# A change to a kernel

A Trainium2 kernel in Tile. Each change is traced through the code before it is run; then its result is given, and at the end why.

## The inputs

From the reference program:

~~~python
D_MODEL = 1024
BATCH = 1
SEQ = 512
DEPTH = 2
N_HEADS = 8
N_KV_HEADS = 2
HEAD_DIM = 64
GQA_GROUP = N_HEADS // N_KV_HEADS
ATTN_WIDTH = N_HEADS * HEAD_DIM
KV_WIDTH = N_KV_HEADS * HEAD_DIM
WINDOW = 128
BLOCK = 128
ROPE_THETA = 500000.0
ROT_DIM = HEAD_DIM // 4
POOL_SIZES = (2, 4, 8, 16)
POOL_WIDTH = D_MODEL // 2
POOL_GROUP = POOL_WIDTH // len(POOL_SIZES)
N_BRANCHES = 2
IN_WIDTH = ATTN_WIDTH + 2 * KV_WIDTH + POOL_WIDTH + N_BRANCHES * D_MODEL
D_FF = 2816
EPS = 1e-6
kernel_name = "hybrid_swa_pool_macaron_encoder"
_drawn_inputs = setup_inputs
def setup_inputs(seed: int = 0) -> dict:
    key = jax.random.key(seed)
    ks = jax.random.split(key, 22)
    L = DEPTH
    return {
        "x": jax.random.normal(ks[0], (BATCH, SEQ, D_MODEL), jnp.float32),
        "ffn1_norm": _gain(ks[1], (L, D_MODEL)),
        "ffn1_w1": _w(ks[2], (L, D_MODEL, D_FF), D_MODEL),
        "ffn1_w3": _w(ks[3], (L, D_MODEL, D_FF), D_MODEL),
        "ffn1_w2": _w(ks[4], (L, D_FF, D_MODEL), D_FF),
        "mix_norm": _gain(ks[5], (L, D_MODEL)),
        "w_in": _w(ks[6], (L, D_MODEL, IN_WIDTH), D_MODEL),
        "b_gate": 0.02 * jax.random.normal(ks[7], (L, N_BRANCHES * D_MODEL), jnp.float32),
        "attn_sink": 0.5 * jax.random.normal(ks[8], (L, N_HEADS), jnp.float32),
        "pool_w": _w(ks[9], (L, len(POOL_SIZES), POOL_GROUP, POOL_GROUP), POOL_GROUP),
        "pool_scale": _gain(ks[10], (L, POOL_WIDTH)),
        "w_branch_attn": _w(ks[11], (L, ATTN_WIDTH, D_MODEL), ATTN_WIDTH),
        "w_branch_pool": _w(ks[12], (L, POOL_WIDTH, D_MODEL), POOL_WIDTH),
        "w_out": _w(ks[13], (L, D_MODEL, D_MODEL), D_MODEL),
        "ffn2_norm": _gain(ks[14], (L, D_MODEL)),
        "ffn2_w1": _w(ks[15], (L, D_MODEL, D_FF), D_MODEL),
        "ffn2_w3": _w(ks[16], (L, D_MODEL, D_FF), D_MODEL),
        "ffn2_w2": _w(ks[17], (L, D_FF, D_MODEL), D_FF),
        "final_norm": _gain(ks[18], (D_MODEL,)),
    }
def setup_inputs(seed=0):
    import zlib
    import numpy as np
    out = dict(_drawn_inputs(seed))
    spreads = {}
    factors = {'b_gate': 8.0, 'attn_sink': 25.66}
    for name, (base, spread) in spreads.items():
        noise = np.random.default_rng([zlib.crc32(name.encode()), seed]).standard_normal(out[name].shape)
        drawn = base * np.exp(spread * noise) if base else spread * noise
        out[name] = __import__('jax').numpy.asarray(drawn.astype(out[name].dtype))
    for name, factor in factors.items():
        out[name] = (out[name] * factor).astype(out[name].dtype)
    return out
~~~

## The kernel

This version passes the check below. Lines that stand in the diff are not repeated here, as marked.

~~~python
from contextlib import ExitStack
import numpy as np
import concourse.bass as bass
import concourse.tile as tile
from concourse import mybir
from concourse._compat import with_exitstack
F32 = mybir.dt.float32
F32R = mybir.dt.float32r
AF = mybir.ActivationFunctionType
ALU = mybir.AluOpType
AX = mybir.AxisListType
PSUM = bass.MemoryType.PSUM
P = 128
D = 1024
S = 512
DEPTH = 2
KD = D // P
NT = S // P
H = 8
HD = 64
KVH = 2
GRP = H // KVH
AW = H * HD
KVW = KVH * HD
PW = D // 2
PG = 4
POOLS = (2, 4, 8, 16)
DFF = 2816
KF = DFF // P
ROT = HD // 4
HALF = ROT // 2
WINDOW = 128
# ... lines 33 to 42 stand in the diff
_COLS = {}
def _layout():
    _COLS["g1", 0] = (0, KD)
    _COLS["ident"] = (KD, P)
    at = KD + P
    for l in range(DEPTH):
        for name, n in (("g1", KD), ("gm", KD), ("g2", KD), ("bg", 2 * KD), ("ps", PG), ("sk", H)):
            if (name, l) not in _COLS:
                _COLS[name, l] = (at, n)
                at += n
    for name, n in (("cos", NT * HALF), ("sin", NT * HALF), ("ic", PG * 2 * HALF), ("mask", 3 * P)):
        _COLS[name] = (at, n)
        at += n
    return at
NCOLS = _layout()
@with_exitstack
def encoder_kernel(ctx, tc, x, vec, gfin, w1a, w3a, w2a, w_in, pool_w, w_ba, w_bp, w_out, w1b, w3b, w2b, out):
# ... lines 60 to 66 stand in the diff
    pp = ctx.enter_context(tc.tile_pool(name="pp", bufs=8, space=PSUM))
    counter = [0]
    def uniq(s):
        counter[0] += 1
# ... lines 71 to 78 stand in the diff
        return ap.bitcast(F32)
    vt = cst.tile([P, NCOLS], F32, name="vt")
    first = KD + P
    nc.scalar.dma_start(out=vt[:, :first], in_=vec[:, :first])
    ones = cst.tile([P, P], F32R, name="ones")
    nc.vector.memset(f(ones), 1.0)
    warm = sm.tile([P, 1], F32, tag="warm", name="warm", bufs=1)
    nc.scalar.activation(warm, f(ones)[:, :1], AF.Sigmoid)
    identr = cst.tile([P, P], F32R, name="identr")
    def col(key, i=0, n=1):
        at = _COLS[key][0] + i
        return vt[:, at : at + n]
    ident = col("ident", 0, P)
    blank = tmp(F32R)
    nc.gpsimd.memset(f(blank), 0.0)
    idle = bank()
    for _ in range(WARM):
        nc.tensor.matmul(idle, lhsT=ones, rhs=blank, start=True, stop=True)
    nsk = cst.tile([P, DEPTH * H], F32, name="nsk")
    def tables():
        nc.scalar.dma_start(out=vt[:, first:], in_=vec[:, first:])
# ... lines 100 to 145 stand in the diff
    def ksteps(k0, k1, step=KC):
        return [(k, min(step, k1 - k)) for k in range(k0, k1, step)]
# ... lines 148 to 156 stand in the diff
                        piece(wsrc(w3, k, n, 0, 256))
# ... lines 158 to 170 stand in the diff
    C_KV, C_P, C_GA, C_GB = AW, AW + 2 * KVW, AW + 2 * KVW + PW, AW + 2 * KVW + PW + D
    for l in range(DEPTH):
        plan_ffn(w1a[l], w3a[l], w2a[l], l == 0, False)
        wi = w_in[l]
        for k, n in ksteps(0, KD, 2):
            piece(wsrc(wi, k, n, 0, 512))
        plan_pair(wi, C_KV)
        for c in range(2):
            plan_pair(wi, C_P + 256 * c)
        for c in range(4):
            plan_pair(wi, C_GA + 256 * c)
            if c == 3:
                piece([(0, P, (PG, P), pool_w[l].rearrange("g c d -> c g d"))])
        for c in range(4):
            if c == 0:
                for e in range(ATT_GB):
                    plan_pair(wi, C_GB + 256 * e)
            if c >= ATT_GB:
                plan_pair(wi, C_GB + 256 * c)
            piece(wsrc(w_bp[l], 0, 4, 256 * c, 256))
            rows = w_ba[l].rearrange("(g r d) c -> g d r c", g=KVH, r=GRP)
            piece([(g * HD, (g + 1) * HD, (GRP, 256), rows[g][:, :, 256 * c : 256 * (c + 1)]) for g in range(KVH)])
        for c in range(4):
            plan_pair(w_out[l], 256 * c)
        plan_ffn(w1b[l], w3b[l], w2b[l], False, l == DEPTH - 1)
    def mm3(ps, lh, ll, rh, rl, start, stop):
        nc.tensor.matmul(ps, lhsT=lh, rhs=rh, start=start, stop=False)
        nc.tensor.matmul(ps, lhsT=lh, rhs=rl, start=False, stop=False)
        nc.tensor.matmul(ps, lhsT=ll, rhs=rh, start=False, stop=stop)
    def pair(us, k0=0, k1=KD, between=None):
        ps = [bank(), bank()]
        for k, n in ksteps(k0, k1):
            wh, wl = weights()
            for j in range(n):
                if between is not None:
                    between()
                uh, ul = us[k + j - k0]
                for t in range(2):
                    c = slice(t * P, (t + 1) * P)
                    first, last = k + j == k0, k + j == k1 - 1
                    mm3(ps[t], wh[:, j, c], wl[:, j, c], uh, ul, first, last)
        return ps
# ... lines 213 to 225 stand in the diff
    class Norm:
        def __init__(self):
            self.acc = None
        def add(self, src, eng=None):
            if self.acc is None:
                self.acc = sm.tile([P, 512], F32, tag="acc", name=uniq("acc"), bufs=1)
                nc.scalar.activation(self.acc, src, AF.Square)
            else:
                sq = tmp()
                nc.scalar.activation(sq, src, AF.Square)
                (eng or nc.vector).tensor_tensor(out=self.acc, in0=self.acc, in1=sq, op=ALU.add)
        def split(self):
            self.h, self.l = tmp(F32R), tmp(F32R)
            split_sb(self.acc, self.h, self.l)
        def root(self, r, total, n):
            v, s, t = tmp()[:, :n], tmp()[:, :n], tmp()[:, :n]
            nc.vector.tensor_scalar(v, total, 1.0 / D, EPS, ALU.mult, ALU.add)
            nc.scalar.activation(s, v, AF.Sqrt)
            nc.vector.reciprocal(out=r, in_=s)
            nc.vector.tensor_tensor(out=t, in0=r, in1=r, op=ALU.mult)
            nc.vector.tensor_tensor(out=t, in0=t, in1=v, op=ALU.mult)
            nc.vector.tensor_scalar(t, t, -0.5, 1.5, ALU.mult, ALU.add)
            nc.vector.tensor_tensor(out=r, in0=r, in1=t, op=ALU.mult)
        def rows(self):
            ps = bank()
            nc.tensor.matmul(ps, lhsT=ones, rhs=self.h, start=True, stop=False)
            nc.tensor.matmul(ps, lhsT=ones, rhs=self.l, start=False, stop=True)
            r = sm.tile([P, 512], F32, tag="rrow", name=uniq("rrow"), bufs=1)
            self.root(r, ps, 512)
            return r
        def cols(self):
            ps = bank()
            for t in range(NT):
                c = slice(t * P, (t + 1) * P)
                nc.tensor.matmul(ps[:, 2 * t : 2 * t + 2], lhsT=self.h[:, c], rhs=ones[:, :2], start=True, stop=False)
                nc.tensor.matmul(ps[:, 2 * t : 2 * t + 2], lhsT=self.l[:, c], rhs=ones[:, :2], start=False, stop=True)
            r = sm.tile([P, NT], F32, tag="rcol", name=uniq("rcol"), bufs=2)
            self.root(r, ps[:, : 2 * NT].rearrange("p (t e) -> p t e", e=2)[:, :, 0], NT)
            return r
    xs = []
    for k in range(KD):
# ... lines 267 to 275 stand in the diff
        for k, n in ksteps(0, KD, 2):
# ... lines 277 to 283 stand in the diff
                uh, ul = us[k + j]
                for b in range(2):
                    for t in range(2):
                        c = slice(t * P, (t + 1) * P)
                        mm3(ps[b][t], w[b][0][:, j, c], w[b][1][:, j, c], uh, ul, k + j == 0, k + j == KD - 1)
        return us, norm, ps
    def residual(k, ps, scale, gain):
        if scale == 1.0:
            nc.vector.tensor_tensor(out=xs[k], in0=ps, in1=xs[k], op=ALU.add)
        else:
            nc.vector.scalar_tensor_tensor(out=xs[k], in0=ps, scalar=scale, in1=xs[k], op0=ALU.mult, op1=ALU.add)
        if gain is not None:
            u = gained(xs[k], col(gain, k))
# ... lines 297 to 303 stand in the diff
            ta = []
            for t in range(2):
                a = tmp()
                nc.vector.tensor_tensor(out=a, in0=p[t], in1=r, op=ALU.mult)
                s = tmp()
                nc.scalar.activation(s, a, AF.Sigmoid)
                nc.vector.tensor_tensor(out=a, in0=a, in1=s, op=ALU.mult)
                nc.vector.tensor_tensor(out=a, in0=a, in1=r, op=ALU.mult)
                ta.append(a)
            return ta
        def gated(p, ta, gs):
# ... lines 315 to 347 stand in the diff
        for e in range(2):
# ... lines 349 to 361 stand in the diff
        ps = [[bank() for _ in range(NT)] for _ in range(2)]
        for e in range(2):
            for k, n in ksteps(f0, f1 - KC, 2):
                wh, wl = weights()
                for j in range(n):
                    gh, gl = gs[k + j - f0]
                    for t in range(NT):
                        c = slice(t * P, (t + 1) * P)
                        mm3(ps[e][t], gh[:, c], gl[:, c], wh[:, j, :], wl[:, j, :], k + j == f0, False)
        tail = []
        for e in range(2):
            tail.append([w for _ in ksteps(f1 - KC, f1, 2) for w in weights()])
        for t in range(NT):
            c = slice(t * P, (t + 1) * P)
            ss = sm.tile([P, 2], F32, tag="ss", name=uniq("ss"))
            for e in range(2):
                for k in range(KC):
                    gh, gl = gs[f1 - KC + k - f0]
                    mm3(ps[e][t], gh[:, c], gl[:, c], *tail[e][k], False, k == KC - 1)
                v = xn[t][e]
                nc.vector.scalar_tensor_tensor(out=v, in0=ps[e][t], scalar=0.5, in1=v, op0=ALU.mult, op1=ALU.add)
                sq = tmp()
                nc.scalar.activation(sq, v, AF.Square, accum_out=ss[:, e : e + 1])
                nc.vector.tensor_tensor(out=v, in0=v, in1=gf[e], op=ALU.mult)
            tot, r = (sm.tile([P, 1], F32, tag=n, name=uniq(n)) for n in ("tot", "rf"))
            nc.vector.tensor_tensor(out=tot, in0=ss[:, 0:1], in1=ss[:, 1:2], op=ALU.add)
            Norm().root(r, tot, 1)
            nc.vector.tensor_scalar(xn[t][0], xn[t][0], r, None, ALU.mult)
            nc.sync.dma_start(out=out[c, :512], in_=xn[t][0])
            nc.scalar.activation(xn[t][1], xn[t][1], AF.Copy, scale=r)
            nc.scalar.dma_start(out=out[c, 512:], in_=xn[t][1])
    def mixer(l, us, norm, gain):
        norm.split()
        pq = [bank() for _ in range(NT)]
        for k, n in ksteps(0, KD, 2):
            wh, wl = weights()
            for j in range(n):
                uh, ul = us[k + j]
                for t in range(NT):
                    c = slice(t * P, (t + 1) * P)
                    first, last = k + j == 0, k + j == KD - 1
                    mm3(pq[t], uh[:, c], ul[:, c], wh[:, j, :], wl[:, j, :], first, last)
# ... lines 404 to 410 stand in the diff
            t1, t2 = view[:, :, :HALF], view[:, :, HALF:ROT]
            m = [sm.tile([P, 8, HALF], F32, tag="rope", name=uniq("rope"), bufs=8)[:, :n, :] for _ in range(4)]
            for o, a, b in ((m[0], t1, c), (m[1], t2, s), (m[2], t2, c), (m[3], t1, s)):
                nc.vector.tensor_tensor(out=o, in0=a, in1=b, op=ALU.mult)
            nc.vector.tensor_tensor(out=t1, in0=m[0], in1=m[1], op=ALU.subtract)
            nc.vector.tensor_tensor(out=t2, in0=m[2], in1=m[3], op=ALU.add)
        qs = [[], []]
        for t in range(NT):
# ... lines 419 to 425 stand in the diff
                nc.vector.tensor_tensor(out=v[:, :, 1, :], in0=src, in1=f(v[:, :, 0, :]), op=ALU.subtract)
                qs[g].append(q)
        pk = [bank() for _ in range(NT)]
        for k, n in ksteps(0, KD):
            wh, wl = weights()
            for j in range(n):
                uh, ul = us[k + j]
                for t in range(NT):
# ... lines 434 to 441 stand in the diff
            for g in range(KVH):
                src = pk[t][:, P + g * HD : P + (g + 1) * HD]
                hi, lo = (vs[g][:, t * P + e * HD : t * P + (e + 1) * HD] for e in (g, 1 - g))
                nc.scalar.activation(hi, src, AF.Copy, scale=rc[:, t : t + 1])
                nc.vector.scalar_tensor_tensor(
                    out=lo, in0=src, scalar=rc[:, t : t + 1], in1=f(hi), op0=ALU.mult, op1=ALU.subtract
                )
        ks = []
        for t in range(NT):
# ... lines 451 to 457 stand in the diff
            for u in range(2):
                nc.vector.tensor_tensor(out=v[:, :, 1, u, :], in0=kv, in1=f(v[:, :, 0, u, :]), op=ALU.subtract)
            ks.append(q)
        pls, wins = [], []
        def finish(n):
            for _ in range(n):
                g = len(pls)
                w = POOLS[g]
                s, a = wins.pop(0)
                o = tmp()
                nc.vector.scalar_tensor_tensor(
                    out=o, in0=s[:, PAD : PAD + S], scalar=1.0 / w, in1=a[:, PAD : PAD + S], op0=ALU.mult, op1=ALU.subtract
                )
                e = w // 2
                for side, at in ((0, 0), (1, S - e)):
                    ic = col("ic", (g * 2 + side) * HALF, e)
                    z = sm.tile([P, HALF], F32, tag="edge", name=uniq("edge"), bufs=4)[:, :e]
                    nc.vector.tensor_tensor(out=z, in0=s[:, PAD + at : PAD + at + e], in1=ic, op=ALU.mult)
                    nc.vector.tensor_tensor(out=o[:, at : at + e], in0=z, in1=a[:, PAD + at : PAD + at + e], op=ALU.subtract)
                pls.append(split_sb(o))
        for c in range(2):
            ps = pair(us)
            if c == 0:
                r = norm.rows()
            for t in range(2):
                g = 2 * c + t
                w = POOLS[g]
                n = S + 2 * PAD
                a = tmp(n=n)
                nc.gpsimd.memset(a[:, :PAD], 0.0)
                nc.gpsimd.memset(a[:, PAD + S :], 0.0)
                nc.vector.tensor_tensor(out=a[:, PAD : PAD + S], in0=ps[t], in1=r, op=ALU.mult)
                s = a
                lo, hi = 1, n
                b = tmp(n=n)
                nc.gpsimd.tensor_tensor(out=b[:, lo:hi], in0=a[:, lo - 1 : hi - 1], in1=a[:, lo:hi], op=ALU.add)
                s = b
                m = 1
                while 2 * m < w:
                    lo, hi = lo + m, hi - m
                    b = tmp(n=n)
                    nc.gpsimd.tensor_tensor(out=b[:, lo:hi], in0=s[:, lo - m : hi - m], in1=s[:, lo + m : hi + m], op=ALU.add)
                    s, m = b, 2 * m
                wins.append((s, a))
            if c == 0:
                finish(2)
        kt = [[None, None], [None, None]]
        qt = [None] * H
        def turn_k(g, e):
            ps = bank()
# ... lines 508 to 532 stand in the diff
            q = qt[h][:, i * P : (i + 1) * P]
            keys = slice(j0 * P, j1 * P)
            nc.tensor.matmul(ps[:, :n], lhsT=q, rhs=kt[g][0][:, keys], start=True, stop=False)
# ... lines 536 to 542 stand in the diff
                scalar=LEAST,
                op0=ALU.add,
                op1=ALU.max,
                accum_out=live[h]["m"][:, i : i + 1],
            )
            if i == NT - 1:
                softmax(h)
        def softmax(h):
            m, nm, den, es, s = (live[h][n] for n in ("m", "nm", "den", "es", "s"))
            k = l * H + h
            nc.vector.tensor_scalar(nm, m, -(HD**-0.5), nsk[:, k : k + 1], ALU.mult, ALU.min)
# ... lines 554 to 560 stand in the diff
            nc.scalar.activation(es, nm, AF.Exp, bias=col(("sk", l), h))
            nc.vector.tensor_tensor(out=den, in0=den, in1=es, op=ALU.add)
# ... lines 563 to 569 stand in the diff
        def turn(h, z):
            j = order[z]
            s = live[h]["s"]
            i0, i1 = span(j)
# ... lines 574 to 582 stand in the diff
        def values(h):
            g, i4 = divmod(h, GRP)
            pts = live.pop(h)["pts"]
            po = bank()
            for z, j in enumerate(order):
                i0, i1 = span(j)
                n = (i1 - i0) * P
                q = slice(i0 * P, i1 * P)
                c = slice(j * P, (j + 1) * P)
                ph, pl = pts[z]
# ... lines 593 to 599 stand in the diff
            nc.vector.tensor_tensor(out=o, in0=po[rows, :], in1=o, op=ALU.add)
            live["out"] = nc.scalar.activation(at_h[i4][rows, :], o, AF.Copy)
            nc.vector.tensor_tensor(out=at_l[i4][rows, :], in0=o, in1=f(at_h[i4][rows, :]), op=ALU.subtract)
        heads = [g * GRP + i for i in range(GRP) for g in range(KVH)]
        steps = []
        for n in range(H + 2):
            if n == 0:
                steps += [(turn_k, 0, 0), (turn_k, 0, 1), (turn_q, heads[0]), (turn_k, 1, 0), (turn_k, 1, 1)]
            if n < H - 1:
                steps.append((turn_q, heads[n + 1]))
            if n < H:
                steps += [(scores, heads[n], i) for i in range(NT)]
            if 0 <= n - 2 < H:
                steps.append((values, heads[n - 2]))
            if 0 <= n - 1 < H:
                steps += [(turn, heads[n - 1], z) for z in range(NT)]
        total, slots, done = len(steps), (4 + ATT_GB) * KD - ATT_WAIT, [-ATT_WAIT, 0]
        def attend():
            done[0] += 1
            while done[1] * slots < done[0] * total and done[1] < total:
                fn, *a = steps[done[1]]
                fn(*a)
                done[1] += 1
        mix = []
        gates = []
# ... lines 625 to 631 stand in the diff
                with tc.issue_after(live["max"].ins):
                    finish(1)
            if c == 3:
                wh, wl = weights()
                for g in range(PG):
                    ps = bank()
                    mm3(ps, wh[:, g, :], wl[:, g, :], pls[g][0], pls[g][1], True, True)
# ... lines 639 to 645 stand in the diff
        for _ in range(ATT_GB):
            gate_b(attend)
        zs = []
        for c in range(4):
            if c >= ATT_GB:
                gate_b()
            with tc.issue_after(live["out"].ins):
                for t in range(2):
                    k = 2 * c + t
                    nc.scalar.activation(gbs[k], gbs[k], AF.Sigmoid, bias=col(("bg", l), KD + k))
                    nc.scalar.activation(gates[k], gates[k], AF.Sigmoid, bias=col(("bg", l), k))
            yp = pair(mix, 0, 4)
            for t in range(2):
                nc.vector.tensor_tensor(out=gbs[2 * c + t], in0=yp[t], in1=gbs[2 * c + t], op=ALU.mult)
            ya = pair(list(zip(at_h, at_l)), 0, 4)
            for t in range(2):
                a = gates[2 * c + t]
                nc.vector.tensor_tensor(out=a, in0=ya[t], in1=a, op=ALU.mult)
                nc.vector.tensor_tensor(out=a, in0=a, in1=gbs[2 * c + t], op=ALU.add)
                zs.append(split_sb(a))
        nx["us"], nx["norm"] = [], Norm()
        for c in range(4):
            ps = pair(zs)
            for t in range(2):
                residual(2 * c + t, ps[t], 1.0, gain)
        return nx["us"], nx["norm"]
# ... lines 672 to 681 stand in the diff
def _tables():
    freq = np.float32(1.0) / (np.float32(THETA) ** (np.arange(0, ROT, 2, dtype=np.float32) / np.float32(ROT)))
    ang = np.arange(S, dtype=np.float32)[:, None] * freq[None, :]
    fold = lambda a: a.reshape(NT, P, HALF).transpose(1, 0, 2).reshape(P, NT * HALF)
    ic = np.ones((PG, 2, HALF), np.float32)
    t = np.arange(S)
    for g, w in enumerate(POOLS):
        cnt = np.clip(t + w // 2, 0, S) - np.clip(t - w // 2, 0, S)
        ic[g, 0, : w // 2] = 1.0 / cnt[: w // 2]
        ic[g, 1, : w // 2] = 1.0 / cnt[S - w // 2 :]
    q = np.arange(P)[:, None]
    k = np.arange(3 * P)[None, :] - P
    mask = np.where(np.abs(q - k) <= WINDOW, 0.0, NEG)
    rows = np.broadcast_to(ic.reshape(1, -1), (P, PG * 2 * HALF))
    return [a.astype(np.float32) for a in (fold(np.cos(ang)), fold(np.sin(ang)), rows, mask)]
def kernel(**inputs):
    import concourse.bacc as _bacc
    import concourse.tile as _tile
    from concourse.bass_utils import run_bass_kernel_spmd as _run
    a = {k: np.ascontiguousarray(v) for k, v in inputs.items()}
    fold = lambda v: v.reshape(-1, P).T
    cols = [fold(a["ffn1_norm"][0]), np.eye(P, dtype=np.float32)]
    for l in range(DEPTH):
        cols += [fold(a["ffn1_norm"][l])] if l else []
        cols += [fold(a[n][l]) for n in ("mix_norm", "ffn2_norm", "b_gate", "pool_scale")]
        cols.append(np.broadcast_to(a["attn_sink"][l][None, :], (P, H)))
    vec = np.ascontiguousarray(np.concatenate(cols + _tables(), axis=1))
    send = {"x": np.ascontiguousarray(a["x"].reshape(S, D).T), "vec": vec, "gfin": a["final_norm"]}
    send.update({n: a[n] for n in _WEIGHTS})
    nc = _bacc.Bacc("TRN2", target_bir_lowering=False, num_devices=1)
    arrays, args = {}, []
    for name, v in send.items():
        arrays[f"in_{name}_dram"] = v
        args.append(nc.dram_tensor(f"in_{name}_dram", v.shape, mybir.dt.from_np(v.dtype), kind="ExternalInput").ap())
    args.append(nc.dram_tensor("out_0_dram", (S, D), F32, kind="ExternalOutput").ap())
    with _tile.TileContext(nc) as tc:
        encoder_kernel(tc, *args)
    r = _run(nc, [arrays], core_ids=[0])
    return r.results[0]["out_0_dram"].reshape(1, S, D)
~~~

## The check

Each version is built for the chip and then run in the instruction-level simulator with its race detector on. The run must end, and the outputs must be finite and agree with the reference within bounds. A version can fail by a data race, a semaphore race, a deadlock, NaN or inf, wrong values, a read of memory that it has not written, or a refusal by the build. The simulator fills memory that was never written with NaN and refuses most reads of bytes that still belong to an earlier tile. Tile gives a tile its slot at its first write; tiles of one tag take their slots in the order in which the code first writes them, while other ready work may be reordered; a deadlock over slots is found when the kernel is built.

## Change 1, to the kernel above

~~~diff
--- before.py
+++ after.py
@@ -33,10 +33,15 @@
 THETA = 500000.0
 EPS = 1e-6
 PAD = 16
+HT = S // 2
+ACTS = 23
+RAWS = 9
+SPLITS = 4
 NEG = -1e30
 LEAST = -3e38
 KC = 4
-HALVES = ((0, 12), (12, 22))
+LEAD = 9
+PORTIONS = ((0, 6), (6, 14), (14, 22))
 ATT_WAIT = 4
 ATT_GB = 4
 WARM = 9
@@ -60,7 +65,7 @@
     nc = tc.nc
     cst = ctx.enter_context(tc.tile_pool(name="cst", bufs=1))
     xp = ctx.enter_context(tc.tile_pool(name="xp", bufs=1))
-    act = ctx.enter_context(tc.tile_pool(name="act", bufs=56))
+    act = ctx.enter_context(tc.tile_pool(name="act", bufs=ACTS))
     wp = ctx.enter_context(tc.tile_pool(name="wp", bufs=4))
     tp = ctx.enter_context(tc.tile_pool(name="tp", bufs=2))
     sm = ctx.enter_context(tc.tile_pool(name="sm", bufs=4))
@@ -71,8 +76,19 @@
         return f"{s}_{counter[0]}"
     def bank(shape=(P, 512)):
         return pp.tile(list(shape), F32, tag="bank", name=uniq("bank"))
-    def slot(dt=F32, n=512):
-        return act.tile([P, n], dt, tag="slot", name=uniq("slot"))
+    def big(dt=F32R):
+        return act.tile([P, 1024], dt, tag="big", name=uniq("big"))
+    def two(dt=F32R, pool=None):
+        t = (pool or big)(dt)
+        return t[:, :512], t[:, 512:]
+    pending = {}
+    def slot(dt=F32, key="any"):
+        if key in pending:
+            return pending.pop(key)
+        a, pending[key] = two(dt)
+        return a
+    def raw_tile(dt=F32):
+        return wp.tile([P, 1024], dt, tag="raw", name=uniq("raw"), bufs=RAWS)
     def tmp(dt=F32, n=512):
         return tp.tile([P, n], dt, tag="tmp", name=uniq("tmp"), bufs=8)
     def f(ap):
@@ -100,46 +116,55 @@
         nc.vector.tensor_copy(out=identr, in_=ident)
         for l in range(DEPTH):
             nc.vector.tensor_scalar(nsk[:, l * H : (l + 1) * H], col(("sk", l), 0, H), -1.0, None, ALU.mult)
-    specs = []
+    uses = []
+    events = {}
     held = set()
-    state = {"load": 0, "split": 0, "use": 0}
-    raws, parts = {}, {}
-    LOAD_AHEAD, SPLIT_AHEAD = 4, 2
+    state = {"use": 0, "event": -LEAD}
+    raws, parts, loaded = {}, {}, set()
+    def event(at, fn, *args):
+        events.setdefault(max(at, -LEAD), []).append((fn, args))
     def piece(parts_of):
-        specs.append(parts_of)
-    def do_load(i):
-        raw = wp.tile([P, 1024], F32, tag="raw", name=uniq("raw"), bufs=3)
-        for lo, hi, shape, src in specs[i]:
+        i = len(uses)
+        uses.append(parts_of)
+        event(i - 4, do_load, i, parts_of)
+        event(i - 2, do_split, i)
+    def load(raw, parts_of):
+        for lo, hi, shape, src in parts_of:
             k, c = shape
             nc.sync.dma_start(out=raw[lo:hi, : k * c].rearrange("p (k c) -> p k c", k=k), in_=src)
-        raws[i] = raw
+    def do_load(i, parts_of):
+        if i not in loaded:
+            loaded.add(i)
+            raws[i] = raw_tile()
+            load(raws[i], parts_of)
     def do_split(i):
+        if i in parts:
+            return
         raw = raws.pop(i)
-        k, c = specs[i][0][2]
-        n = k * c
+        k, c = uses[i][0][2]
         if i in held:
             parts[i] = [split_sb(raw[:, j * c : (j + 1) * c]) for j in range(k)]
             return
-        wh = wp.tile([P, 1024], F32R, tag="wh", name=uniq("wh"), bufs=3)
-        wl = wp.tile([P, 1024], F32R, tag="wl", name=uniq("wl"), bufs=3)
+        halve(i, raw, k, c)
+    def halve(i, raw, k, c):
+        n = k * c
+        wh = wp.tile([P, 1024], F32R, tag="wh", name=uniq("wh"), bufs=SPLITS)
+        wl = wp.tile([P, 1024], F32R, tag="wl", name=uniq("wl"), bufs=SPLITS)
         nc.scalar.activation(wh[:, :n], raw[:, :n], AF.Copy)
         nc.vector.tensor_tensor(out=wl[:, :n], in0=raw[:, :n], in1=f(wh[:, :n]), op=ALU.subtract)
         parts[i] = (
             wh[:, :n].rearrange("p (k c) -> p k c", k=k),
             wl[:, :n].rearrange("p (k c) -> p k c", k=k),
         )
-    def ahead():
-        while state["load"] < min(len(specs), state["use"] + LOAD_AHEAD):
-            do_load(state["load"])
-            state["load"] += 1
-        while state["split"] < min(len(specs), state["use"] + SPLIT_AHEAD):
-            do_split(state["split"])
-            state["split"] += 1
+    def upto(i):
+        while state["event"] <= i:
+            for fn, args in events.pop(state["event"], []):
+                fn(*args)
+            state["event"] += 1
     def weights():
         i = state["use"]
-        ahead()
+        upto(i)
         state["use"] += 1
-        ahead()
         return parts.pop(i)
     def wsrc(w, k0, kn, c0, cn):
         return [(0, P, (kn, cn), w[k0 * P : (k0 + kn) * P, c0 : c0 + cn].rearrange("(k p) c -> p k c", p=P))]
@@ -148,9 +173,40 @@
     def plan_pair(w, c0, k0=0, k1=KD):
         for k, n in ksteps(k0, k1):
             piece(wsrc(w, k, n, c0, 256))
+    def plan_seven(w1, w3, c0):
+        i = len(uses)
+        uses.extend([None] * 7)
+        t = {}
+        def fetch(name, w, k):
+            t[name] = raw_tile()
+            load(t[name], wsrc(w, k, KC, c0, 256))
+        def combine(out, a, op, b):
+            if out not in t:
+                t[out] = raw_tile()
+            nc.vector.tensor_tensor(out=t[out], in0=t[a], in1=t[b], op=op)
+        def ready(j, name):
+            halve(i + j, t[name], KC, 256)
+        event(i - 8, fetch, "21", w3, 0)
+        event(i - 8, fetch, "22", w3, KC)
+        event(i - 7, fetch, "11", w1, 0)
+        event(i - 6, fetch, "12", w1, KC)
+        event(i - 4, combine, "s3", "11", ALU.subtract, "21")
+        event(i - 3, combine, "21", "21", ALU.add, "22")
+        event(i - 3, ready, 0, "11")
+        event(i - 2, combine, "11", "11", ALU.subtract, "21")
+        event(i - 1, ready, 1, "12")
+        event(i, ready, 2, "11")
+        event(i, combine, "12", "12", ALU.add, "11")
+        event(i + 1, ready, 3, "21")
+        event(i + 2, ready, 4, "s3")
+        event(i + 3, ready, 5, "12")
+        event(i + 4, ready, 6, "22")
     def plan_ffn(w1, w3, w2, first, last):
-        for f0, f1 in HALVES:
+        for f0, f1 in PORTIONS:
             for c in range(f0 // 2, f1 // 2):
+                if f0:
+                    plan_seven(w1, w3, c * 256)
+                    continue
                 if first and c == 0:
                     for k, n in ksteps(0, KD, 2):
                         piece(wsrc(w1, k, n, 0, 256))
@@ -158,13 +214,13 @@
                     continue
                 plan_pair(w1, c * 256)
                 plan_pair(w3, c * 256)
-            if last and f0:
+            if last and f1 == KF:
                 for k0, k1 in ((f0, f1 - KC), (f1 - KC, f1)):
                     for e in range(2):
                         for k, n in ksteps(k0, k1, 2):
                             piece(wsrc(w2, k, n, e * 512, 512))
                             if k1 == f1:
-                                held.add(len(specs) - 1)
+                                held.add(len(uses) - 1)
                 continue
             for d in range(KD // 2):
                 plan_pair(w2, d * 256, f0, f1)
@@ -213,13 +269,13 @@
     def turned(ps, half):
         nc.tensor.matmul(ps, lhsT=half, rhs=identr, start=True, stop=True)
     def split_sb(src, hi=None, lo=None):
-        hi = slot(F32R) if hi is None else hi
-        lo = slot(F32R) if lo is None else lo
+        if hi is None:
+            hi, lo = two()
         nc.scalar.activation(hi, src, AF.Copy)
         nc.vector.tensor_tensor(out=lo, in0=src, in1=f(hi), op=ALU.subtract)
         return hi, lo
     def gained(src, g):
-        hi, lo = slot(F32R), slot(F32R)
+        hi, lo = two()
         nc.scalar.activation(hi, src, AF.Copy, scale=g)
         nc.vector.scalar_tensor_tensor(out=lo, in0=src, scalar=g, in1=f(hi), op0=ALU.mult, op1=ALU.subtract)
         return hi, lo
@@ -267,9 +323,8 @@
         xs.append(xp.tile([P, 512], F32, name=f"x{k}"))
         nc.sync.dma_start(out=xs[k], in_=x[k * P : (k + 1) * P, :])
         if k % 2 == 0:
-            while state["load"] < (2, 2, 3, 3)[k // 2]:
-                do_load(state["load"])
-                state["load"] += 1
+            for i in range((2, 2, 3, 3)[k // 2]):
+                do_load(i, uses[i])
     def opening():
         us, norm = [], Norm()
         ps = [[bank(), bank()], [bank(), bank()]]
@@ -277,7 +332,7 @@
             for j in range(n):
                 us.append(gained(xs[k + j], col(("g1", 0), k + j)))
                 if j == 0:
-                    ahead()
+                    upto(state["use"])
             w = [weights(), weights()]
             for j in range(n):
                 norm.add(xs[k + j], nc.gpsimd)
@@ -297,7 +352,7 @@
             nx["us"].append(u)
             nx["norm"].add(xs[k])
     nx = {}
-    def ffn(us, norm, gain, ups=None):
+    def ffn(us, norm, g, gain, ups=None):
         r = None
         late = []
         def gate(p):
@@ -315,33 +370,137 @@
             for t in range(2):
                 nc.vector.tensor_tensor(out=ta[t], in0=p[t], in1=ta[t], op=ALU.mult)
                 gs.append(split_sb(ta[t]))
-        for hf, (f0, f1) in enumerate(HALVES):
-            last = hf == len(HALVES) - 1
+        for f0, f1 in PORTIONS:
+            last = f1 == KF
             gs = []
             for c in range(f0 // 2, f1 // 2):
-                if c == 0:
+                if f0:
+                    seven(forms, gs)
+                elif c == 0:
                     late = ups or [pair(us), pair(us)]
-                    continue
-                pa = pair(us)
-                if late:
+                elif c == 1:
+                    pa = pair(us)
                     norm.split()
                     r = norm.rows()
                     gated(late[1], gate(late[0]), gs)
-                    late = []
-                ta = gate(pa)
-                gated(pair(us), ta, gs)
-                if last and gain is None and c - f0 // 2 < NT:
-                    natural(c - f0 // 2)
+                    ta = gate(pa)
+                    gated(pair(us), ta, gs)
+                    forms, steps = factors(g, r)
+                else:
+                    ta = gate(pair(us, between=steps))
+                    gated(pair(us, between=steps), ta, gs)
             if last and gain is None:
+                for t in range(NT):
+                    natural(t)
                 closing(gs, f0, f1)
                 return None, None
             if last:
                 nx["us"], nx["norm"] = [], Norm()
             for d in range(KD // 2):
-                ps = pair(gs, f0, f1)
+                ps = pair(gs, f0, f1, None if f0 else steps)
+                if not f0 and d == KD // 2 - 1:
+                    steps(True)
                 for t in range(2):
                     residual(2 * d + t, ps[t], 0.5, gain if last else None)
         return nx["us"], nx["norm"]
+    def factors(g, r):
+        b = {}
+        forms = {}
+        def scaled(k, t):
+            n = f"{1 + k // KC}{1 + t}"
+            if n not in b:
+                b[n] = big(F32)
+            c = slice(t * HT, (t + 1) * HT)
+            nc.vector.scalar_tensor_tensor(
+                out=b[n][:, k % KC * HT : (k % KC + 1) * HT], in0=xs[k][:, c], scalar=col(g, k), in1=r[:, c],
+                op0=ALU.mult, op1=ALU.mult,
+            )
+        def combine(out, x, op, y):
+            if out not in b:
+                b[out] = big(F32)
+            nc.vector.tensor_tensor(out=b[out], in0=b[x], in1=b[y], op=op)
+        def ready(n):
+            src, hi, lo = b.pop(n), big(), big()
+            nc.scalar.activation(hi, src, AF.Copy)
+            nc.vector.tensor_tensor(out=lo, in0=src, in1=f(hi), op=ALU.subtract)
+            forms[n] = [v.rearrange("p (k c) -> p k c", k=KC) for v in (hi, lo)]
+        todo = [(scaled, k, t) for k in range(KD) for t in range(2)]
+        todo += [
+            (combine, "t1", "12", ALU.subtract, "11"),
+            (ready, "11"),
+            (combine, "t2", "t1", ALU.subtract, "22"),
+            (combine, "t4", "21", ALU.add, "t2"),
+            (ready, "21"),
+            (ready, "t2"),
+            (ready, "t1"),
+            (combine, "12", "22", ALU.subtract, "12"),
+            (ready, "12"),
+            (ready, "22"),
+            (ready, "t4"),
+        ]
+        first = len(todo) - 11
+        calls = [0]
+        def steps(rest=False):
+            calls[0] += 1
+            n = calls[0] - 1
+            for _ in range(len(todo) if rest else 1 if n < 16 or n % 2 else 0):
+                if todo:
+                    fn, *a = todo.pop(0)
+                    fn(*a)
+        return forms, steps
+    def seven(forms, gs):
+        def product(ps, b, start):
+            wh, wl = weights()
+            bh, bl = forms[b]
+            for k in range(KC):
+                for t in range(2):
+                    c = slice(t * P, (t + 1) * P)
+                    o = ps[:, t * HT : (t + 1) * HT]
+                    last = k == KC - 1
+                    nc.tensor.matmul(
+                        o, lhsT=wh[:, k, c], rhs=bh[:, k, :], start=start and k + t == 0, stop=False, skip_group_check=True
+                    )
+                    nc.tensor.matmul(o, lhsT=wh[:, k, c], rhs=bl[:, k, :], start=False, stop=False, skip_group_check=True)
+                    nc.tensor.matmul(o, lhsT=wl[:, k, c], rhs=bh[:, k, :], start=False, stop=last, skip_group_check=True)
+        def kept(ps):
+            v = tmp()
+            nc.scalar.activation(v, ps, AF.Copy)
+            return v
+        def silu(a):
+            s = tmp()
+            nc.scalar.activation(s, a, AF.Sigmoid)
+            nc.vector.tensor_tensor(out=a, in0=a, in1=s, op=ALU.mult)
+        gh, gl = (big().rearrange("p (s h c) -> p s h c", s=2, h=2) for _ in range(2))
+        def hidden(h, v):
+            src, hi, lo = v.rearrange("p (s c) -> p s c", s=2), gh[:, :, h, :], gl[:, :, h, :]
+            nc.scalar.activation(hi, src, AF.Copy)
+            nc.vector.tensor_tensor(out=lo, in0=src, in1=f(hi), op=ALU.subtract)
+        x, y, z = bank(), bank(), bank()
+        product(x, "11", True)
+        p1 = kept(x)
+        product(z, "21", True)
+        a1 = tmp()
+        nc.vector.tensor_tensor(out=a1, in0=z, in1=p1, op=ALU.add)
+        silu(a1)
+        product(x, "t2", False)
+        u2 = kept(x)
+        product(y, "t1", True)
+        p5 = kept(y)
+        product(x, "12", False)
+        u3 = kept(x)
+        b2 = p5
+        nc.vector.tensor_tensor(out=b2, in0=u3, in1=p5, op=ALU.add)
+        product(y, "22", False)
+        a2 = u2
+        nc.vector.tensor_tensor(out=a2, in0=y, in1=u2, op=ALU.add)
+        silu(a2)
+        product(x, "t4", False)
+        nc.vector.tensor_tensor(out=a1, in0=x, in1=a1, op=ALU.mult)
+        hidden(0, a1)
+        nc.vector.tensor_tensor(out=b2, in0=b2, in1=a2, op=ALU.mult)
+        hidden(1, b2)
+        for s in range(2):
+            gs.append(tuple(v[:, s, :, :].rearrange("p h c -> p (h c)") for v in (gh, gl)))
     xn, gf = [], []
     def natural(t):
         halves = []
@@ -349,13 +508,13 @@
             ps = bank()
             for k in range(KD // 2):
                 nc.tensor.transpose(ps[:, k * P : (k + 1) * P], xs[e * (KD // 2) + k][:, t * P : (t + 1) * P], ident)
-            v = slot()
+            v = slot(key="xn")
             nc.scalar.activation(v, ps, AF.Copy)
             halves.append(v)
         xn.append(halves)
         if t == 0:
             for e in range(2):
-                v = slot()
+                v = slot(key="gf")
                 nc.sync.dma_start(out=v, in_=gfin[e * 512 : (e + 1) * 512].partition_broadcast(P))
                 gf.append(v)
     def closing(gs, f0, f1):
@@ -404,7 +563,7 @@
         rc = norm.cols()
         qn = []
         for t in range(NT):
-            q = slot()
+            q = slot(key="qn")
             nc.scalar.activation(q, pq[t], AF.Copy, scale=rc[:, t : t + 1])
             qn.append(q)
         def rope(view, n, c, s):
@@ -419,7 +578,7 @@
             tabs = [col(n, t * HALF, HALF)[:, None, :].broadcast_to([P, H, HALF]) for n in ("cos", "sin")]
             rope(qn[t].rearrange("p (h d) -> p h d", h=H), H, *tabs)
             for g in range(KVH):
-                q = slot(F32R)
+                q = slot(F32R, f"qs{g}")
                 v = q.rearrange("p (h e d) -> p h e d", h=GRP, e=2)
                 src = qn[t].rearrange("p (h d) -> p h d", h=H)[:, g * GRP : (g + 1) * GRP, :]
                 nc.scalar.activation(v[:, :, 0, :], src, AF.Copy)
@@ -434,8 +593,8 @@
                     c = slice(t * P, (t + 1) * P)
                     first, last = k + j == 0, k + j == KD - 1
                     mm3(pk[t][:, :256], uh[:, c], ul[:, c], wh[:, j, :], wl[:, j, :], first, last)
-        kn = slot()
-        vs = [slot(F32R) for _ in range(KVH)]
+        kn = tmp()
+        vs = two()
         for t in range(NT):
             c = slice(t * P, (t + 1) * P)
             nc.scalar.activation(kn[:, c], pk[t][:, :P], AF.Copy, scale=rc[:, t : t + 1])
@@ -451,7 +610,7 @@
             kv = kn[:, t * P : (t + 1) * P].rearrange("p (g d) -> p g d", g=KVH)
             tabs = [col(n, t * HALF, HALF)[:, None, :].broadcast_to([P, KVH, HALF]) for n in ("cos", "sin")]
             rope(kv, KVH, *tabs)
-            q = slot(F32R)
+            q = slot(F32R, "ks")
             v = q.rearrange("p (g e u d) -> p g e u d", g=KVH, e=2, u=2)
             for u in range(2):
                 nc.scalar.activation(v[:, :, 0, u, :], kv, AF.Copy)
@@ -508,25 +667,28 @@
             for t in range(NT):
                 at = (g * 2 + e) * P
                 turned(ps[:, t * P : (t + 1) * P], ks[t][:, at : at + P])
-            kt[g][e] = slot(F32R)
+            kt[g][e] = slot(F32R, "kt")
             nc.scalar.activation(kt[g][e], ps, AF.Copy)
         def turn_q(h):
             g, i = divmod(h, GRP)
             ps = bank()
             for t in range(NT):
                 turned(ps[:, t * P : (t + 1) * P], qs[g][t][:, i * P : (i + 1) * P])
-            qt[h] = slot(F32R)
+            qt[h] = slot(F32R, "qt")
             nc.scalar.activation(qt[h], ps, AF.Copy)
-        offs = {1: 0, 2: 384, 0: 768, 3: 1024}
+        offs = {1: (0, 0), 2: (0, 384), 0: (1, 0), 3: (1, 256)}
         at_h, at_l = [None] * GRP, [None] * GRP
         live = {}
+        def block(s, i, at, n):
+            part, o = offs[i]
+            return s[part][:, o + at : o + at + n]
         def span(i):
             return max(0, i - 1), min(NT, i + 2)
         def scores(h, i):
             g = h // GRP
             if i == 0:
                 live[h] = {n: sm.tile([P, NT], F32, tag=n, name=uniq(n)) for n in ("m", "nm", "den", "es")}
-                live[h]["s"] = tp.tile([P, 1280], F32, tag="s", name=uniq("s"), bufs=2)
+                live[h]["s"] = raw_tile(), tmp()
             j0, j1 = span(i)
             n = (j1 - j0) * P
             ps = bank()
@@ -536,7 +698,7 @@
             nc.tensor.matmul(ps[:, :n], lhsT=q, rhs=kt[g][1][:, keys], start=False, stop=True)
             at = 0 if i else P
             live["max"] = nc.vector.tensor_tensor_reduce(
-                out=live[h]["s"][:, offs[i] : offs[i] + n],
+                out=block(live[h]["s"], i, 0, n),
                 in0=ps[:, :n],
                 in1=col("mask", at, n),
                 scale=1.0,
@@ -554,7 +716,7 @@
             for i in range(NT):
                 j0, j1 = span(i)
                 n = (j1 - j0) * P
-                v = s[:, offs[i] : offs[i] + n]
+                v = block(s, i, 0, n)
                 nc.scalar.activation(
                     v, v, AF.Exp, bias=nm[:, i : i + 1], scale=HD**-0.5, accum_out=den[:, i : i + 1]
                 )
@@ -563,7 +725,7 @@
             nc.vector.reciprocal(out=den, in_=den)
             for i in range(NT):
                 j0, j1 = span(i)
-                v = s[:, offs[i] : offs[i] + (j1 - j0) * P]
+                v = block(s, i, 0, (j1 - j0) * P)
                 nc.vector.tensor_scalar(v, v, den[:, i : i + 1], None, ALU.mult)
             live[h] = {"s": s, "pts": []}
         order = (0, 3, 1, 2)
@@ -574,9 +736,12 @@
             n = (i1 - i0) * P
             ps = bank()
             for i in range(i0, i1):
-                at = offs[i] + (j - span(i)[0]) * P
-                nc.tensor.transpose(ps[:, (i - i0) * P : (i - i0 + 1) * P], s[:, at : at + P], ident)
-            ph, pl = slot(F32R), slot(F32R)
+                at = (j - span(i)[0]) * P
+                nc.tensor.transpose(ps[:, (i - i0) * P : (i - i0 + 1) * P], block(s, i, at, P), ident)
+            if z != 1:
+                live[h]["big"] = big()
+            at = 0 if z != 1 else 512
+            ph, pl = (live[h]["big"][:, at + e * n : at + (e + 1) * n] for e in range(2))
             nc.scalar.activation(ph[:, :n], ps[:, :n], AF.Copy)
             nc.vector.tensor_tensor(out=pl[:, :n], in0=ps[:, :n], in1=f(ph[:, :n]), op=ALU.subtract)
             live[h]["pts"].append((ph, pl))
@@ -593,7 +758,7 @@
                 nc.tensor.matmul(po[:, q], lhsT=vs[g][:, c], rhs=ph[:, :n], start=z == 0, stop=False)
                 nc.tensor.matmul(po[:, q], lhsT=vs[g][:, c], rhs=pl[:, :n], start=False, stop=z == NT - 1)
             if at_h[i4] is None:
-                at_h[i4], at_l[i4] = slot(F32R), slot(F32R)
+                at_h[i4], at_l[i4] = two(F32R, raw_tile)
             rows, rest = (slice(e * HD, (e + 1) * HD) for e in (g, 1 - g))
             o = tmp()[rows, :]
             nc.scalar.activation(o, po[rest, :], AF.Copy)
@@ -625,7 +790,7 @@
         for c in range(4):
             ps = pair(us, between=attend)
             for t in range(2):
-                y = slot()
+                y = slot(key="y")
                 nc.vector.tensor_tensor(out=y, in0=ps[t], in1=r, op=ALU.mult)
                 gates.append(y)
             if c in (1, 2):
@@ -639,7 +804,7 @@
                     mix.append(gained(ps, col(("ps", l), g)))
         def gate_b(between=None):
             for p in pair(us, between=between):
-                a = slot()
+                a = slot(key="gb")
                 nc.vector.tensor_tensor(out=a, in0=p, in1=r, op=ALU.mult)
                 gbs.append(a)
         gbs = []
@@ -672,10 +837,10 @@
     us, norm, ups = opening()
     tables()
     for l in range(DEPTH):
-        us, norm = ffn(us, norm, ("gm", l), ups)
+        us, norm = ffn(us, norm, ("g1", l), ("gm", l), ups)
         ups = None
         us, norm = mixer(l, us, norm, ("g2", l))
-        us, norm = ffn(us, norm, ("g1", l + 1) if l + 1 < DEPTH else None)
+        us, norm = ffn(us, norm, ("g2", l), ("g1", l + 1) if l + 1 < DEPTH else None)
 _WEIGHTS = [
     "ffn1_w1", "ffn1_w3", "ffn1_w2", "w_in", "pool_w", "w_branch_attn", "w_branch_pool", "w_out", "ffn2_w1", "ffn2_w3", "ffn2_w2",
 ]
~~~

### Trace

Step 1, the hunks in order.
- Constants: `ACTS = 23`, `RAWS = 9`, `SPLITS = 4`, three `PORTIONS` of the hidden width.
- Pools: `act` goes from 56 slots of [P,512] to 23 `big` tiles of [P,1024]. `slot(key=...)` hands out halves of a big tile; `two()` gives hi and lo in one.
- Weight feed: an event table replaces `ahead`; raw has 9 buffers, wh and wl 4 each.
- `plan_seven` and `seven`: a seven-product 2x2 block scheme over w1, w3 and token halves, accumulating in banks x, y, z.
- `factors`: scaled inputs and their sums, issued through `steps`.
- `natural` is moved before `closing`.
- Mixer: keyed slots, `kn` in tmp, score tile split between raw and tmp, transposed probabilities in `big`, `at_h`/`at_l` in raw.

Step 2, algebra. On the weight side, s3 = A11-A21, "21" becomes S1 = A21+A22, "11" becomes A11-S1 = -S2, and "12" becomes A12-S2 = S4. On the input side, t1 = B12-B11, t2 = t1-B22 = -T2, t4 = B21+t2 = -T4, and "12" = B22-B12. Then x holds P1, then P1+P6 (two minus signs cancel), then +P7, then -P4, which is C21. Bank y holds P5, then P5+P3; `a2 = y + u2` is C12. `b2 = u3 + p5` is C22 and `a1 = z + p1` is C11. All four outputs are right.

Step 3, accumulate flags. `start=start and k + t == 0` starts only the first matmul of the t=0 half. By the Trainium skill's PSUM page that clears the bits of the whole 2 KiB bank, so the t=1 half overwrites on its first write. Later products with `start` False add. The half [P,256] lies inside one bank. Closed.

Step 4, does `scaled` read xs after `residual` alters it? Portion (0,6) has c=0,1,2; c=2 makes two pairs of 8 calls, and `n < 16` pops one each: all 16 `scaled` entries run before the d loop. The d loop gives 24 calls, 12 of them odd, for 11 entries. Closed by `steps(True)` as well.

Step 5, the feed. At use e, splits e, e+1, e+2 are live: 3 of 4. Between sevens, use i+4 has 4, 5, 6 and the next 0: 4 of 4, with product 3 already issued. The opening takes two at once: 4. Raw for back-to-back sevens peaks at about 8 of 9. In attention: at most 4 `at` tiles, 2 score tiles, 2 weights: 8. Tmp in attention: 4 window tiles, 2 score parts, one scratch: 7 of 8. Closed.

Step 6, space in bytes: act 94208, raw 36864, wh/wl 32768, tmp 8*544*4 = 17408, xp 16384, vt 744*4 = 2976, ones/identr/nsk 1088, acc and rrow 4096, rope 2048: 207840, and about 1,100 of small tiles. The limit is about 208 KiB. It fits.

Step 7, big tiles in the FFN. Forms 14 plus 8 for a portion's `gs` is 22. Portion 0 ends with 6 `gs` plus 14 forms, peaking at 21. `closing`: 8 held, 4 xn, 1 gf, 8 gs: 21. These fit 23.

Step 8, big tiles in attention. Is 23 enough? There are 84 steps over `slots` = 8*8-4 = 60, with `done` starting at -4. After the 8 calls of gate c=0, 4*84/60 gives 6 steps; after c=1, 12*84/60 gives 17; after c=2, 28.
The list is: 1-6 turn_k and turn_q, 7-10 scores of head index 0, 11 turn_q index 2, 12-15 scores index 1, 16-19 turn index 0 with z=0..3, 20 turn_q index 3, 21-24 scores, 25 `values` index 0, 26-29 turn index 1.

Step 9, holders when step 19 writes its tile:
- us: 8, one per `gained`, still needed by gates c=2,3 and `gate_b`.
- qs: keys qs0 and qs1, four halves each: 4, needed until the last turn_q of their group (steps 50 and 60).
- vs: 1. kt: 2, used by all scores. ks: released after step 5.
- qt: the tile of indices 0 and 1 is released after step 15; the tile of 2 and 3 counts 1.
- pls: `finish(2)` gave 2, `if c in (1, 2)` at c=1 gave a third: 3.
- y: c=0 and c=1, two halves each: 2.
- probabilities: z=0 and z=1 share one, z=2 and z=3 take one each (`if z != 1`): 3.
The sum is 8+4+1+2+1+3+2+3 = 24, against 23.

Step 10, does the passing version contradict such a count? Counted the same way, this point holds 16+8+2+4+1+6+4+8 = 49 of 56 there. Near step 40 a strict program-order count exceeds 56 in that version, so being over in program order alone does not prove a deadlock: reordered work can release tiles. For instance, `values` there can run ahead, because its head's probabilities already have slots. The test must therefore be whether anything can release the 24th tile here.

Step 11, release test. Blocked: the copy of z=3, holding its bank. `values` index 0 reads that very tile last (order 0,3,1,2), so it cannot finish and keeps its bank; its three tiles stay held or wanted. The qt tile of 2 and 3 needs the scores of index 3 (steps 31-34). Those come in bank order after turn index 1 (four banks, whose copies need bigs behind the blocked one) and after gate pair c=2 (two banks, whose `y` also needs a big behind it). Banks held: 1 + 1 + 4 + 2 = 8, all of `pp`. Step 30 `turn_q` then has no bank, and the scores of index 3 never start. us waits for later gate pairs, pls for banks at c=3, qs for steps 50 and 60. Nothing in the holder list is released.

Step 12, remaining places. Score offsets stay within 768 of 1024 and 512 of 512. Probability offsets reach 1024 and 768. `at` rows are written for both g before `pair`. `natural` before `closing` follows the last residual. These are clean.

Step 13, weighing. The values and flags look right. The one fault is the `big` tag in the mixer: 24 tiles are wanted with 23 slots, and every route to a release passes through the eight PSUM banks, which fill up. Slots are taken in code order, so no reordering avoids it. The forecast is a slot deadlock found during the build; the remaining uncertainty is a miscount by one tile.

Verdict before the run: it deadlocks (chance of passing: 22 in 100).

### Result

The version passed the check. It also gave the right result on a Trainium2 chip.

## Why change 1 passed

A near version deadlocked:

~~~text
DeadlockException: Deadlock detected!
Tile big_690_4369 (needed by I-4370, InstActivation from kernel.py::742) is waiting for a slot of tag 'big' of pool 'act' (bufs=22); all of that tag's slots are held by big_446_3132, big_448_3138, big_458_3207, big_460_3214, big_470_3283, big_472_3290, big_482_3359, big_484_3366, big_515_3536, big_516_3539, big_525_3566, big_526_3569, big_542_3699, big_582_3876, big_586_3887, big_613_4017, big_618_4049, big_621_4075, big_638_4143, big_656_4227, big_660_4238, big_688_4357.
[cut]
~~~

From that version to this one:

~~~diff
--- before.py
+++ after.py
@@ -35,5 +35,5 @@
 PAD = 16
 HT = S // 2
-ACTS = 22
+ACTS = 23
 RAWS = 9
 SPLITS = 4
@@ -410,18 +410,18 @@
             n = f"{1 + k // KC}{1 + t}"
             if n not in b:
-                b[n] = big()
+                b[n] = big(F32)
             c = slice(t * HT, (t + 1) * HT)
             nc.vector.scalar_tensor_tensor(
-                out=f(b[n])[:, k % KC * HT : (k % KC + 1) * HT], in0=xs[k][:, c], scalar=col(g, k), in1=r[:, c],
+                out=b[n][:, k % KC * HT : (k % KC + 1) * HT], in0=xs[k][:, c], scalar=col(g, k), in1=r[:, c],
                 op0=ALU.mult, op1=ALU.mult,
             )
         def combine(out, x, op, y):
             if out not in b:
-                b[out] = big()
-            nc.vector.tensor_tensor(out=f(b[out]), in0=f(b[x]), in1=f(b[y]), op=op)
+                b[out] = big(F32)
+            nc.vector.tensor_tensor(out=b[out], in0=b[x], in1=b[y], op=op)
         def ready(n):
-            hi, lo = big(), b.pop(n)
-            nc.scalar.activation(hi, f(lo), AF.Copy)
-            nc.vector.tensor_tensor(out=lo, in0=f(lo), in1=f(hi), op=ALU.subtract)
+            src, hi, lo = b.pop(n), big(), big()
+            nc.scalar.activation(hi, src, AF.Copy)
+            nc.vector.tensor_tensor(out=lo, in0=src, in1=f(hi), op=ALU.subtract)
             forms[n] = [v.rearrange("p (k c) -> p k c", k=KC) for v in (hi, lo)]
         todo = [(scaled, k, t) for k in range(KD) for t in range(2)]
@@ -739,5 +739,8 @@
                 at = (j - span(i)[0]) * P
                 nc.tensor.transpose(ps[:, (i - i0) * P : (i - i0 + 1) * P], block(s, i, at, P), ident)
-            ph, pl = two()
+            if z != 1:
+                live[h]["big"] = big()
+            at = 0 if z != 1 else 512
+            ph, pl = (live[h]["big"][:, at + e * n : at + (e + 1) * n] for e in range(2))
             nc.scalar.activation(ph[:, :n], ps[:, :n], AF.Copy)
             nc.vector.tensor_tensor(out=pl[:, :n], in0=ps[:, :n], in1=f(ph[:, :n]), op=ALU.subtract)
~~~

The tightest place is the `big` tag in the mixer. At the first head's last turn, 8 us, 4 qs, 1 vs, 2 kt, 1 qt, 3 pls and 2 y tiles make 21, and its probabilities need three more against 23. It holds because a tile is released after its own readers. The matmuls of `values` take one z at a time (`start=z == 0`), so those for z=0 and z=1 finish with the shared tile before z=3 is needed. That frees a slot for z=3.

The near version shows the margin. Its message names the activation after `ph, pl = two()`. The id spacing fits the same 21 tiles plus one probability tile, `big_688_4357`; `big_690_4369` is likely the next z of the second head. That head's `values` (step 35) comes after the `y` and `pls` tiles of gate c=2 and after step 30, a `turn_q` that needs a new `big` slot, and their banks wait behind the blocked tile, so its tiles cannot be counted on to drain one by one. With `ACTS = 23` and `if z != 1:`, z=0 and z=1 fit in one tile and z=2 has a slot: 21 + 2 = 23. Scores of index 3 then likely free the qt tile for later requests. The diff's third edit, in `factors`, touches only tiles that are released before the mixer. Which of the two mixer edits alone suffices is not run. The rule (slot at first write, release after the last accessor) comes from Tile's stated behaviour; the message gives the holders.

The trace in hindsight. Step 11 went wrong: "`values` index 0 reads that very tile last (order 0,3,1,2), so it cannot finish and keeps its bank; its three tiles stay held or wanted". It took the whole function as one reader. The loop `for z, j in enumerate(order)` issues separate matmuls, and those of z=0 and z=1 need only the tile already written, so that tile is freed. Its own step 10 had allowed, for the earlier version, that `values` can run ahead.

The bank count fails with it. `values` index 0 is step 25, ahead of the turns of index 1 (26-29), and step 20 pops a pending qt half, so nothing between step 19 and step 25 needs another `big` slot. The four banks for index 1 cannot be charged against it.

Step 9's fixed count of 21 is right and agrees with the near version's holders; its 24 is a demand in program order, not an occupancy that must occur at once. Step 13's "no reordering avoids it" falls with step 11.

To carry over. When a pool is cut close to its demand, release each tile at its own last reading instruction rather than at the end of the function that reads it, and then repeat the count for the next head, whose readers come later in slot order.
